# A change to a kernel

A Trainium2 kernel in raw Bass. Each change is traced through the code before it is run; then its result is given, and at the end why.

## The inputs

From the reference program:

~~~python
D_MODEL = 1024
BATCH = 1
SEQ = 1024
DEPTH = 1
HEAD_DIM = 64
Q_BLOCK = 128
CONV_WIDTH = 3
CONV_CH = 256
DSA_HEADS = 4
IDX_HEADS = 4
IDX_DIM = 64
DSA_TOPK_MAX = 256
FOX_HEADS = 4
SWA_HEADS = 4
SWA_KV_HEADS = 2
WINDOW = 128
N_BRANCH = 4
BRANCH_WIDTH = 256
D_FF = -(-8 * D_MODEL // (3 * 256)) * 256
RMS_EPS = 1e-6
N_MOD = 6
IN_SIZES = (
    CONV_CH, CONV_CH, CONV_CH,
    DSA_HEADS * HEAD_DIM, HEAD_DIM, HEAD_DIM,
    IDX_HEADS * IDX_DIM, IDX_DIM, IDX_HEADS,
    FOX_HEADS * HEAD_DIM, FOX_HEADS * HEAD_DIM, FOX_HEADS * HEAD_DIM, FOX_HEADS,
    SWA_HEADS * HEAD_DIM, SWA_KV_HEADS * HEAD_DIM, SWA_KV_HEADS * HEAD_DIM,
    N_BRANCH * D_MODEL,
)
IN_WIDTH = sum(IN_SIZES)
kernel_name = "hybrid_gated_parallel_mixers"
_drawn_inputs = setup_inputs
def setup_inputs(seed: int = 0) -> dict:
    key = jax.random.key(seed)
    ks = jax.random.split(key, 16)
    nrm = lambda k, shape, s: jax.random.normal(k, shape, jnp.float32) * s
    return {
        "x": nrm(ks[0], (BATCH, SEQ, D_MODEL), 1.0),
        "c": nrm(ks[1], (BATCH, D_MODEL), 1.0),
        "w_ada": nrm(ks[2], (DEPTH, D_MODEL, N_MOD * D_MODEL), 0.5 * D_MODEL ** -0.5),
        "b_ada": nrm(ks[3], (DEPTH, N_MOD * D_MODEL), 0.02),
        "norm_g": 1.0 + nrm(ks[4], (DEPTH, 4, D_MODEL), 0.05),
        "w_in": nrm(ks[5], (DEPTH, D_MODEL, IN_WIDTH), D_MODEL ** -0.5),
        "conv_w": nrm(ks[6], (DEPTH, CONV_WIDTH, CONV_CH), CONV_WIDTH ** -0.5),
        "fox_bias": 2.0 + nrm(ks[7], (DEPTH, FOX_HEADS), 0.5),
        "swa_sinks": nrm(ks[8], (DEPTH, SWA_HEADS), 0.5),
        "w_branch": nrm(ks[9], (DEPTH, N_BRANCH, BRANCH_WIDTH, D_MODEL), BRANCH_WIDTH ** -0.5),
        "w_o": nrm(ks[10], (DEPTH, D_MODEL, D_MODEL), D_MODEL ** -0.5),
        "w_gate": nrm(ks[11], (DEPTH, D_MODEL, D_FF), D_MODEL ** -0.5),
        "w_up": nrm(ks[12], (DEPTH, D_MODEL, D_FF), D_MODEL ** -0.5),
        "w_down": nrm(ks[13], (DEPTH, D_FF, D_MODEL), D_FF ** -0.5),
    }
def setup_inputs(seed=0):
    import zlib
    import numpy as np
    out = dict(_drawn_inputs(seed))
    spreads = {}
    factors = {'fox_bias': 2.905, 'swa_sinks': 8.0}
    for name, (base, spread) in spreads.items():
        noise = np.random.default_rng([zlib.crc32(name.encode()), seed]).standard_normal(out[name].shape)
        drawn = base * np.exp(spread * noise) if base else spread * noise
        out[name] = __import__('jax').numpy.asarray(drawn.astype(out[name].dtype))
    for name, factor in factors.items():
        out[name] = (out[name] * factor).astype(out[name].dtype)
    return out
~~~

## The kernel

This version passes the check below. Parts that the changes do not touch are left out, as marked.

~~~python
from contextlib import ExitStack, contextmanager
import concourse.bass as bass
from concourse import mybir
F32 = mybir.dt.float32
F32R = mybir.dt.float32r
BF16 = mybir.dt.bfloat16
ALU = mybir.AluOpType
ACT = mybir.ActivationFunctionType
P = 128
D = 1024
L = 1024
KT = D // P
TT = L // P
HALF = 512
HD = 64
HEADS = 4
BW = 256
BT = BW // P
FF = -(-8 * D // (3 * 256)) * 256
FT = FF // P
FG = FT // 2
TOPK = min(256, L // 4)
KB0 = TOPK // P
WINDOW = 128
EPS = 1e-6
SCORE_ROUNDS, SWA_ROUNDS = 3, (5, 7)
BIG = 1e30
TAKEN = -3e38
VD, VF, VS, VWI, VFF = 0, 64, 320, 448, 452
VN = 456
T_IDX, T_CONV, T_FOX, T_SWA, T_AFS = 0, 3, 9, 13, 16
T_DSA = T_AFS + 3 * KT
T_GD = T_DSA + 2
T_WO = T_GD + KT
T_WO2 = T_WO + KT
T_FFN = T_WO2 + KT
GT = (KT + BT) * P
FFN_AT = (0, 1, 3, 5)
FFN_AHEAD = ((1,), (2, 3), (4, 5), (6,))
U_FOX, U_SWA, U_DSA = 0, HEADS * TT, HEADS * TT + TT
O_FOX, O_SWA, O_DSA = 0, 2 * TT, 3 * TT
MIX0 = 1
class Order:
    def __init__(self, eng, sem):
        self.eng, self.sem, self.base, self.k = eng, sem, 0, 0
    def mark(self, ins):
        ins.then_inc(self.sem, 1)
        self.k += 1
    def wait(self):
        self.eng.wait_ge(self.sem, self.base + self.k)
    def then_wait(self, ins):
        self.mark(ins)
        self.wait()
    @contextmanager
    def loop(self, n, per):
        start = self.base + self.k
        with self.eng.Fori(0, n) as i:
            self.base, self.k = start + i * per, 0
            yield i
            assert self.k == per, (self.k, per)
        self.base, self.k = start + n * per, 0
def build(nc, x, w_z, w_v, w_gates, w_o, w_ffn, w_ada, cols, rows, per_head, consts, window_bias, distance, out):
    with ExitStack() as ctx:
        def sb(name, shape, dt=F32):
            return ctx.enter_context(nc.sbuf_tensor(name, shape, dt))
        def sem(name):
            return ctx.enter_context(nc.semaphore(name))
# ... lines 68 to 98 left out
        ps = ctx.enter_context(nc.psum_tensor("ps", [P, 8, HALF], F32))
        ya_dram = nc.dram_tensor("ya_dram", (P, BT, L), F32, kind="Internal").ap()
        key_dram = nc.dram_tensor("key_dram", (HD, 2, L), F32, kind="Internal").ap()
        mix_dram = nc.dram_tensor("mix_dram", (P, KT, L), F32, kind="Internal").ap()
# ... lines 103 to 132 left out
        def y_hi(buf):
            return y_t[:, buf, 0]
        def y_lo(buf):
            return y_t[:, buf, 1]
# ... lines 137 to 155 left out
        rows_of = [slice(0, HD), slice(HD, P)]
        def lo_halves(T):
            return 2 * sum(t < T for t in stack_order)
        s_pack = sem("s_pack")
# ... lines 160 to 182 left out
        s_zf = sem("s_zf")
        s_z_lo = sem("s_z_lo")
# ... lines 185 to 240 left out
        def group_of(u):
            kind, b, h = units[u]
            if kind == "fox":
                return O_FOX + h // 2 * TT + TT - 1 - b, h % 2 == 0, h % 2 == 1
            if kind == "swa":
                return O_SWA + b, True, True
            return O_DSA + TT - 1 - b, h == 0, h == HEADS - 1
        def group_bank(u):
            return ps[:, 2 + group_of(u)[0] % 2, :]
        def group_turned(u, y):
            kind, b, h = units[u]
            src = group_bank(u)[:, BW:2 * BW].rearrange("p (c n) -> p c n", c=BT)
            q = slice(b * P, (b + 1) * P)
            if kind == "fox":
                return y[:, h // 2, q], src[:, 0]
            return y[:, :, q], src
        def window_cols(ap, b):
            v = ap.rearrange("p (h n) -> p h n", h=HEADS)
            return v[:, :, P:2 * P] if b == 0 else v
        def logits_ps(u):
            return ps[:, 4 + 2 * (u % 2):6 + 2 * (u % 2), :].rearrange("p a n -> p (a n)")
        def z_dest(T, half):
            c = slice(half * HALF, (half + 1) * HALF)
            if T < T_FOX:
                return z[:, (0, 1, 2, 3, 0, 2)[T - T_CONV], c], 1.0
            if T < T_AFS:
                return z[:, T - T_SWA, c], HD ** -0.5 if T < T_SWA + 2 else 1.0
            assert False, T
        def wo_place(T):
            dt, half = (T - T_WO) % KT, int(T >= T_WO2)
            return dt, half, 6 * half + dt % 2
        def o_banks(t):
            b = 6 if t > TT // 2 and t % 2 else 4
            return ps[:, b:b + 2, :]
        def stack_scale(T):
            return HD ** -0.5 if stacks[T][0] == "q" and T >= T_FOX else 1.0
        def stack_parts(T):
            _, hi, lo = stacks[T]
            return list(zip(rows_of, hi, lo))
        def score_units(n):
            every = [(b, h) for b in range(KB0, TT) for h in range(HEADS)]
            last = 2 * (T_FOX - T_CONV) - 5
            upto = [len(every) * max(m, 0) // last for m in range(last + 1)] + [len(every)] * 5
            return [(i, *every[i]) for i in range(upto[n - 1] if n else 0, upto[n])]
        def gate_tiles(T):
            return T_AFS <= T < T_DSA or T_GD <= T < T_WO
        def width(T):
            return GT if gate_tiles(T) else D
# ... lines 289 to 292 left out
        def _(sp):
# ... lines 294 to 296 left out
            def ada_load(n, chunk, k):
                if n >= 3:
                    sp.wait_ge(s_ada_used, n - 2)
                sp.dma_start(ada_raw[n % 3], w_ada[chunk, k]).then_inc(s_ada[n % 3], 16)
            def tile_load(T, src, i=0, step=0):
                if T >= 2:
                    sp.wait_ge(s_w_lo, T - 1 + i * step)
                sp.dma_start(raw[:, T % 2, 0:src.shape[-1]], src).then_inc(s_raw[T % 2], 16)
            def x_load(t):
                sp.dma_start(xs[:, t], x[t * P:(t + 1) * P, :]).then_inc(s_xt[t], 16)
# ... lines 307 to 315 left out
            for T in range(T_AFS):
                tile_load(T, w_z[T])
                if T == T_CONV + 2:
                    sp.wait_ge(s_z_lo, lo_halves(T_CONV))
                    for i, place in enumerate((stacks[T_IDX + 2][1][1], stacks[T_IDX + 2][2][1])):
                        sp.dma_start(key_dram[:, i, :], place[rows_of[1]].bitcast(F32)).then_inc(s_key_out, 16)
                if T == T_FOX:
                    for ch in range(BT):
                        sp.wait_ge(s_conv, ch + 1)
                        sp.dma_start(ya_dram[:, ch, :], pt[ch]).then_inc(s_ya_out, 16)
            sp.wait_ge(s_moved[T_FOX + 1], 32)
            sp.dma_start(region_d[:, :], window_bias).then_inc(s_table, 16)
            for j in range(2):
# ... lines 329 to 348 left out
            for k in range(KT):
                for j in range(4):
                    ada_load(2 * KT + 4 * k + j, 2 + j, k)
                T = T_GD + 2 + k
# ... lines 353 to 371 left out
        def _(pe):
            def product(o, a_hi, a_lo, m_hi, m_lo, first, last):
                pe.matmul(o, a_hi, m_hi, start=first, stop=False)
                pe.matmul(o, a_hi, m_lo, start=False, stop=False)
                return pe.matmul(o, a_lo, m_hi, start=False, stop=last)
            def tile_half(o, slot, half, k0=0, n=KT, m_hi=h_hi, m_lo=h_lo, ready=None):
                for k in range(n):
                    if ready is not None:
                        pe.wait_ge(ready, k + 1)
                    w = slice((k0 + k) * P, (k0 + k + 1) * P)
                    c = slice(half * HALF, (half + 1) * HALF)
                    mm = product(o, w_t[:, slot, 0, w], w_t[:, slot, 1, w], m_hi[:, k, c], m_lo[:, k, c],
                                 k == 0, k == n - 1)
                return mm
            def turn_x(t):
                pe.wait_ge(s_norm, t + 1)
                if t >= 2:
                    pe.wait_ge(s_hval, 2 * (t - 1))
                for k in range(KT):
                    mm = pe.transpose(ps[:, 2 * (t % 2) + k // 4, (k % 4) * P:(k % 4 + 1) * P],
                                      xs[:, t, k * P:(k + 1) * P], ident)
                mm.then_inc(s_ht, 1)
            def norm_x1(t):
                pe.wait_ge(s_norm, TT + t + 1)
                pe.wait_ge(s_hval, 2 * TT + max(t - 1, 0))
                if t >= 2:
                    pe.wait_ge(s_hval_act, t - 1)
                for k in range(KT):
                    mm = pe.matmul(ps[:, 2 * (t % 2) + k // 4, (k % 4) * P:(k % 4 + 1) * P],
                                   x1[:, t, k * P:(k + 1) * P], diag[:, t % 2, :], start=True, stop=True)
                mm.then_inc(s_ht, 1)
            pe.wait_ge(s_pack, 48)
            for c in range(2):
                pe.wait_ge(s_ada_used, (c + 1) * KT)
                for k in range(KT):
                    mm = pe.matmul(ps[:, 5, c * KT + k:c * KT + k + 1], ada_sum1[:, c, k * P:(k + 1) * P],
                                   ones[:, 0:1], start=True, stop=True)
            mm.then_inc(s_mod, 1)
            def token_major(t):
                pe.wait_ge(s_h, 2 * (t + 1))
                if t >= 2:
                    pe.wait_ge(s_vn, t - 1)
                c = slice(t * P, (t + 1) * P)
                for k in range(KT):
                    if t == 0 and k == KT // 2:
                        pe.wait_ge(s_vw_lo[1], 1)
                    mm = product(ps[:, 4 + t % 2, 0:VN], h_hi[:, k, c], h_lo[:, k, c], vw_hi[:, k, :],
                                 vw_lo[:, k, :], k == 0, k == KT - 1)
                mm.then_inc(s_v, 1)
# ... lines 421 to 428 left out
            token_major(TT - 1)
            def z_half(T, half):
                e = 2 * T + half
                if half == 0:
                    pe.wait_ge(s_w_lo, T + 1)
                if e >= 2:
                    pe.wait_ge(s_zf, e - 1)
                if T - 1 in stacks:
                    pe.wait_ge(s_z_lo, lo_halves(T - 1) + half + 1)
                tile_half(ps[:, half, :], T % 2, half).then_inc(s_z, 1)
            def z_group(T0, n):
                for T in range(T0, T0 + n):
                    z_half(T, 0)
                    z_half(T, 1)
            def wo_tile(T):
                _, half, bank = wo_place(T)
                pe.wait_ge(s_w_lo, T + 1)
                pe.wait_ge(s_zf, 2 * (T - (T > T_WO)))
                tile_half(ps[:, bank, :], T % 2, half, ready=s_mix_lo if T == T_WO else None).then_inc(s_z, 2)
            def stack_product(o, Tq, keys_of, head, q, k):
                i = head % 2
                keys, keys_lo = keys_of
                queries, hi_rows = stacks[Tq][1][i], rows_of[i]
                pe.matmul(o, queries[:, q], keys[i][:, k], start=True, stop=False)
                return pe.matmul(o, queries[hi_rows, q], keys_lo[hi_rows, k], start=False, stop=True)
            pe.wait_ge(s_hval, 2 * TT)
            z_group(T_IDX, T_CONV - T_IDX)
            for n in range(2 * (T_FOX - T_CONV)):
                z_half(T_CONV + n // 2, n % 2)
                for r, b, h in score_units(n):
                    if r == 0:
                        pe.wait_ge(s_z_lo, lo_halves(T_CONV))
                        for T in range(T_IDX, T_CONV):
                            pe.wait_ge(s_moved[T], 32)
# ... lines 463 to 471 left out
            def forget_sums(h0):
                for j in range(2):
                    pe.wait_ge(s_fu, h0 + j + 1)
                    if h0 == 0:
                        pe.wait_ge(s_relu, r)
                    for c in range(2):
                        mm = pe.matmul(ps[:, 4 + 2 * j + c, :], minus, lg[j][:, c * HALF:(c + 1) * HALF],
                                       start=True, stop=True)
                    mm.then_inc(s_fp, 1)
            def logits(u):
                kind, b, h = units[u]
                if u >= 2:
                    pe.wait_ge(s_lg, u - 1)
                o = logits_ps(u)
                q = slice(b * P, (b + 1) * P)
                if kind == "swa":
                    for hh in range(HEADS):
                        pp = slice((hh // 2) * HD, (hh // 2 + 1) * HD)
                        c0 = 0 if b else P
                        mm = pe.matmul(o[:, hh * 2 * P + c0:(hh + 1) * 2 * P], z[pp, hh % 2, q],
                                       z[pp, 2, (b - 1) * P + c0:(b + 1) * P], start=True, stop=True)
                else:
                    if u == U_DSA + 2:
                        pe.wait_ge(s_moved[T_DSA + 1], 32)
                    if kind == "fox":
                        Tq, keys_of = T_FOX + h // 2, fox_keys[h // 2]
                    else:
                        Tq, keys_of = T_DSA + h // 2, dsa_keys
                    masked = kind == "fox" or b < KB0
                    for c0 in range(0, (b + 1) * P, HALF):
                        c1 = min(c0 + HALF, (b + 1) * P)
                        here = masked and c1 == (b + 1) * P
                        mm = stack_product(o[:, c0:c1], Tq, keys_of, h, q, slice(c0, c1))
                        if here:
                            mm = pe.matmul(o[:, q], ident_b[:, :], tri_b[:, :], start=False, stop=True,
                                           skip_group_check=True)
                mm.then_inc(s_logit, 1)
            def turn(u):
                kind, b, h = units[u]
                if u in (U_FOX, U_DSA):
                    pe.wait_ge(s_z_lo, lo_halves(T_SWA if u == U_FOX else T_GD))
                pe.wait_ge(s_exp, u + 1)
                if u >= 1:
# ... lines 515 to 521 left out
            def values(u):
                kind, b, h = units[u]
                g, first, last = group_of(u)
                pe.wait_ge(s_pt, u + 1)
                if first and g >= 2:
                    pe.wait_ge(s_of, g - 1)
                bank = group_bank(u)
                if kind == "swa":
                    cs = (0, 1) if b else (1,)
                    parts = [(hh, [(2 * hh + c, b - 1 + c, VS + hh // 2 * HD) for c in cs]) for hh in range(HEADS)]
                elif kind == "fox":
                    parts = [(h % 2, [(c, c, VF + h * HD) for c in range(b + 1)])]
                else:
                    parts = [(h, [(c, c, VD) for c in range(b + 1)])]
                for col, terms in parts:
                    for n, (c, block_, v0) in enumerate(terms):
                        mm = pe.matmul(bank[:, col * HD:(col + 1) * HD], pt[u % 2][:, c * P:(c + 1) * P],
                                       vn[:, block_, v0:v0 + HD], start=n == 0, stop=n == len(terms) - 1)
                mm.then_inc(s_pv, 1)
            def turn_out(u):
                g, _, last = group_of(u)
                if not last:
                    return
                pe.wait_ge(s_y_tok, g + 1)
                for c in range(1 if units[u][0] == "fox" else BT):
                    mm = pe.transpose(group_bank(u)[:, BW + c * P:BW + (c + 1) * P],
                                      y_tok[g % 2][:, c * P:(c + 1) * P], ident)
                mm.then_inc(s_turned, 1)
            def attention(u0, n):
                end = u0 + n
                logits(u0)
                logits(u0 + 1)
                for u in range(u0, end):
                    if u + 2 < end:
                        logits(u + 2)
                    turn(u)
                    if u - 2 >= u0:
                        turn_out(u - 2)
                    if u > u0:
                        values(u - 1)
                turn_out(end - 2)
                values(end - 1)
                turn_out(end - 1)
            z_group(T_FOX, 2)
            forget_sums(0)
            z_group(T_FOX + 2, 2)
            pe.wait_ge(s_forget, 2)
            for T in (T_FOX, T_FOX + 2):
                pe.wait_ge(s_moved[T], 32)
            attention(U_FOX, 2 * TT)
            pe.wait_ge(s_pt, 2 * TT)
            z_group(T_SWA, 1)
            forget_sums(2)
            z_group(T_SWA + 1, 2)
            pe.wait_ge(s_forget, 4)
            pe.wait_ge(s_zf, 2 * T_AFS)
            for T in (T_FOX + 1, T_FOX + 3):
                pe.wait_ge(s_moved[T], 32)
            attention(U_FOX + 2 * TT, 2 * TT + TT)
            pe.wait_ge(s_pt, U_DSA)
            pe.wait_ge(s_of, O_DSA)
            def gate_pairs(T0, buf):
                with pe.Fori(0, KT // 2) as i:
                    for j in range(2):
                        pe.wait_ge(s_w_lo, i * 2 + (T0 + j + 1))
                        for half in range(2):
                            pe.wait_ge(s_zf, i * 4 + (2 * (T0 + j) + half - 1))
                            slot = (T0 + j) % 2
                            tile_half(ps[:, half, :], slot, half)
                            tile_half(ps[:, 2 + half, :], slot, half, KT, BT, y_hi(buf), y_lo(buf)) \
                                .then_inc(s_z, 1)
            pe.wait_ge(s_ya, 1)
            gate_pairs(T_AFS, 0)
            gate_pairs(T_AFS + KT, 1)
            pe.wait_ge(s_ys, 1)
            gate_pairs(T_AFS + 2 * KT, 0)
            z_group(T_DSA, T_GD - T_DSA)
            pe.wait_ge(s_moved[T_DSA], 32)
            pe.wait_ge(s_key_in, 64)
            attention(U_DSA, HEADS * TT)
            pe.wait_ge(s_pt, U_DSA + HEADS * TT)
            pe.wait_ge(s_of, O_DSA + TT)
            gate_pairs(T_GD, 1)
            pe.wait_ge(s_ada_used, 6 * KT)
            for j, chunk in ((0, 0), (1, 3)):
                for c in range(2):
                    mm = pe.matmul(ps[:, 4 + 2 * j + c, :], ones, ada_sum2[:, chunk, c * HALF:(c + 1) * HALF],
                                   start=True, stop=True)
            pe.wait_ge(s_zf, 2 * T_WO)
            for c in range(2):
                for k in range(KT):
                    mm = pe.matmul(ps[:, 3, c * KT + k:c * KT + k + 1], ada_sum2[:, 1 + c, k * P:(k + 1) * P],
                                   ones[:, 0:1], start=True, stop=True)
            mm.then_inc(s_mod, 1)
            for T in range(T_WO, T_WO2):
                wo_tile(T)
            pe.wait_ge(s_mod, 4)
            def turn_o(t):
                if t >= 1:
                    pe.wait_ge(s_x1, t if t <= TT // 2 else t - 1)
                for k in range(KT):
                    mm = pe.transpose(o_banks(t)[:, k // 4, (k % 4) * P:(k % 4 + 1) * P],
                                      z[:, k, t * P:(t + 1) * P], ident)
                mm.then_inc(s_ot, 1)
            for dt in range(KT):
                wo_tile(T_WO2 + dt)
                if dt == 0:
                    pe.wait_ge(s_zf, 2 * T_WO2)
                if dt % 2 == 0:
                    turn_o(dt // 2)
                elif dt >= 3:
                    norm_x1((dt - 3) // 2)
            pe.wait_ge(s_zf, 2 * T_FFN)
            turn_o(TT // 2)
            turn_o(TT // 2 + 1)
# ... lines 637 to 641 left out
            with pe.Fori(0, FG) as i:
                for j in range(4):
                    f, up = j // 2, j % 2
                    pe.wait_ge(s_w_lo, i * 6 + (T_FFN + FFN_AT[j] + 1))
                    for half in range(2):
                        if j == 0 and half == 1:
                            pe.wait_ge(s_h, 4 * TT)
                        if f:
# ... lines 650 to 666 left out
        def _(act):
            order = Order(act, act_order)
            def split_hi(T, i=0, step=0, n=None):
                act.wait_ge(s_raw[T % 2], 16 * (T // 2 + 1) + i * (8 * step))
                if T >= 2:
                    act.wait_ge(s_z, 2 * (T - 1) + i * (2 * step))
                n = n or width(T)
                act.activation(w_t[:, T % 2, 0, 0:n], raw[:, T % 2, 0:n], ACT.Copy).then_inc(s_w_hi, 1)
            def z_half(T, half):
                if half == 0:
                    split_hi(T + 1)
                act.wait_ge(s_z, 2 * T + half + 1)
                if T in stacks:
                    c = slice(half * HALF, (half + 1) * HALF)
                    if T == T_FOX and half == 0:
                        act.wait_ge(s_conv, BT)
                    if T == T_FOX + 2 and half == 0:
                        act.wait_ge(s_key_out, 32)
                    for rows_, dst, _ in stack_parts(T):
                        ins = act.activation(dst[rows_, c], ps[rows_, half, :], ACT.Copy, scale=stack_scale(T))
                    ins.then_inc(s_zf, 1)
                    return
                if T == T_CONV + 4 and half == 0:
                    act.wait_ge(s_prod, 1)
                if T == T_CONV + 5 and half == 0:
                    act.wait_ge(s_prod, 2)
                dst, scale = z_dest(T, half)
                act.activation(dst, ps[:, half, :], ACT.Copy, scale=scale).then_inc(s_zf, 1)
            def z_group(T0, n):
                for T in range(T0, T0 + n):
                    z_half(T, 0)
                    z_half(T, 1)
            def h_hi_part(v):
                t, kh = (v // 2) % TT, v % 2
                if v < 2 * TT:
                    act.wait_ge(s_hval, v + 1)
                else:
                    act.wait_ge(s_hval_act if kh else s_hval, t + 1 + (0 if kh else 2 * TT))
                act.activation(h_hi[:, 4 * kh:4 * kh + 4, t * P:(t + 1) * P],
                               h_tmp[:, kh * HALF:(kh + 1) * HALF].rearrange("p (k n) -> p k n", k=4),
                               ACT.Copy).then_inc(s_h_hi, 1)
            def square_sum(src, col, squares):
                order.then_wait(act.activation(squares, src, ACT.Square, accum_out=stat[:, col:col + 1]))
            def banks(b):
                return ps[:, b:b + 2, :].rearrange("p a n -> p (a n)")
            def roots(c0, c1, s):
                act.activation(root[:, c0:c1], stat[:, c0:c1], ACT.Sqrt, scale=1.0 / D,
                               bias=eps[:, 0:1]).then_inc(s, 1)
# ... lines 715 to 717 left out
            def vw_hi_half(i):
                act.wait_ge(s_rawv[i], 16)
                act.activation(vw_hi_flat[:, vw_half[i]], raw_v[:, vw_half[i]], ACT.Copy).then_inc(s_vw_hi, 1)
            def x_root(t):
                act.wait_ge(s_xt[t], 16)
                square_sum(xs[:, t], t, banks(6))
                roots(t, t + 1, s_root)
            def v_out(t):
                act.wait_ge(s_v, t + 1)
                act.activation(vn[:, t, :], ps[:, 4 + t % 2, 0:VN], ACT.Copy).then_inc(s_vn, 1)
# ... lines 728 to 745 left out
            act.activation(lf[:, 1, :], lf[:, 1, :], ACT.Ln, bias=ones[:, 0:1]).then_inc(s_fln, 1)
            z_group(T_IDX, T_CONV - T_IDX)
            for half in range(2 * (T_FOX - T_CONV)):
                z_half(T_CONV + half // 2, half % 2)
                for r, b, h in score_units(half):
                    n = (b + 1) * P
                    act.wait_ge(s_s, r + 1)
                    if r >= 2:
                        act.wait_ge(s_score, r - 1)
                    act.activation(lg[r % 2][:, 0:n], logits_ps(r)[:, 0:n], ACT.Relu).then_inc(s_relu, 1)
            z_group(T_FOX, T_SWA - T_FOX)
            def group_hi(u):
                g, _, last = group_of(u)
                if not last or units[u][0] == "swa":
                    return
                act.wait_ge(s_turned, g + 1)
                dst, src = group_turned(u, y_hi(1))
                act.activation(dst, src, ACT.Copy).then_inc(s_o_hi, 1)
            def exponentials(u):
                kind, b, h = units[u]
                g, first, _ = group_of(u)
                s = u % 2
                act.wait_ge(s_neg, u + 1)
                if first and g >= 4:
                    act.wait_ge(s_y_tok, g - 3)
                if kind == "swa":
                    w = window_cols(lg[s], b)
                    for hh in range(HEADS):
                        act.activation(w[:, hh], w[:, hh], ACT.Exp, bias=neg[:, s, hh:hh + 1],
                                       accum_out=den[:, g % 4, hh:hh + 1])
                    act.activation(sink_e[:, u % 4, :], sink_e[:, u % 4, :], ACT.Exp).then_inc(s_exp, 1)
                else:
                    w = lg[s][:, 0:(b + 1) * P]
                    col = h % 2 if kind == "fox" else h
                    act.activation(w, w, ACT.Exp, bias=neg[:, s, 0:1],
                                   accum_out=den[:, g % 4, col:col + 1]).then_inc(s_exp, 1)
            def attention(u0, n):
                end = u0 + n
                exponentials(u0)
                for u in range(u0, end):
                    kind, b, h = units[u]
                    if u + 1 < end:
                        exponentials(u + 1)
                    act.wait_ge(s_t, u + 1)
                    if u >= u0 + 2:
                        act.wait_ge(s_pv, u - 1)
                    bank = ps[:, 0:2, :].rearrange("p a n -> p (a n)")
                    if kind == "swa":
                        dst, src = window_cols(pt[u % 2], b), window_cols(bank, b)
                    else:
                        dst, src = pt[u % 2][:, 0:(b + 1) * P], bank[:, 0:(b + 1) * P]
                    act.activation(dst, src, ACT.Copy).then_inc(s_pt, 1)
                    if u >= u0 + 2:
                        group_hi(u - 2)
                group_hi(end - 2)
                group_hi(end - 1)
            act.wait_ge(s_ya_out, 16 * BT)
            attention(U_FOX, 2 * TT)
            z_group(T_SWA, T_AFS - T_SWA)
            attention(U_FOX + 2 * TT, 2 * TT + TT)
            act.wait_ge(s_ya_in, 16 * BT)
            act.activation(y_hi(0), ya_back[:, :, :], ACT.Copy).then_inc(s_ya_hi, 1)
            def gate_pairs(T0, m0):
                with act.Fori(0, KT // 2) as i:
                    for j in range(2):
                        T = T0 + j
                        split_hi(T + 1, i, 2, GT)
                        for half in range(2):
                            act.wait_ge(s_z, i * 4 + (2 * T + half + 1))
                            act.wait_ge(s_mix, i * 4 + (MIX0 + m0 + 2 * j + half))
                            act.activation(sig, ps[:, half, :], ACT.Sigmoid)
                            act.activation(prj, ps[:, 2 + half, :], ACT.Copy).then_inc(s_zf, 1)
            gate_pairs(T_AFS, 0)
            act.activation(y_hi(0), y_s, ACT.Copy).then_inc(s_ys_hi, 1)
            gate_pairs(T_AFS + KT, 2 * KT)
            gate_pairs(T_AFS + 2 * KT, 4 * KT)
            z_group(T_DSA, T_GD - T_DSA)
            attention(U_DSA, HEADS * TT)
            gate_pairs(T_GD, 6 * KT)
            for dt in range(KT):
                act.wait_ge(s_mix, MIX0 + 6 * KT + 2 * (dt + 1))
                act.activation(h_hi[:, dt], z[:, dt], ACT.Copy).then_inc(s_mix_hi, 1)
            def wo_tile(T):
                split_hi(T + 1)
                dt, half, bank = wo_place(T)
                act.wait_ge(s_z, 2 * T + 2)
                act.activation(z[:, dt, half * HALF:(half + 1) * HALF], ps[:, bank, :], ACT.Copy).then_inc(s_zf, 2)
            def o_root(t):
                act.wait_ge(s_ot, t + 1)
                square_sum(o_banks(t).rearrange("p a n -> p (a n)"), TT + t, ys[0])
                roots(TT + t, TT + t + 1, s_oroot)
            def x1_root(t):
                act.wait_ge(s_x1, t + 1)
                square_sum(x1[:, t], 2 * TT + t, ys[0])
                roots(2 * TT + t, 2 * TT + t + 1, s_root)
            def h_values(t):
                act.wait_ge(s_ht, TT + t + 1)
                act.wait_ge(s_h, 2 * (TT + t))
                for kk in range(KT // 2, KT):
                    ins = act.activation(h_tmp[:, kk * P:(kk + 1) * P],
                                         ps[:, 2 * (t % 2) + 1, (kk - KT // 2) * P:(kk - KT // 2 + 1) * P],
                                         ACT.Identity, scale=mod_col[:, 3, kk:kk + 1], bias=mod_col[:, 2, kk:kk + 1])
                ins.then_inc(s_hval_act, 1)
            def second_h(t):
                h_values(t)
                h_hi_part(2 * (TT + t))
                h_hi_part(2 * (TT + t) + 1)
# ... lines 853 to 869 left out
            def ffn_group(i, last):
                def split(m):
                    T = T_FFN + m
                    act.wait_ge(s_raw[T % 2], 16 * (T // 2 + 1) + i * 48)
                    if m in (2, 4):
                        dst = y_hi(1)[:, m // 2 - 1, :]
                    else:
                        j = {0: 0, 1: 1, 3: 2, 5: 3, 6: 4}[m]
                        act.wait_ge(s_z, i * 8 + (2 * (T_FFN + j) - 2))
                        dst = w_t[:, (T_FFN + j) % 2, 0, 0:D]
                    act.activation(dst, raw[:, T % 2, 0:D], ACT.Copy).then_inc(s_w_hi, 1)
# ... lines 881 to 906 left out
        def _(pool):
            order = Order(pool, pool_order)
            pool.memset(eps[:, :], EPS).then_inc(s_mix, 1)
            def split_lo(T, i=0, step=0, n=None):
                n = n or width(T)
                pool.wait_ge(s_w_hi, T + 1 + i * step)
                pool.tensor_tensor(w_t[:, T % 2, 1, 0:n], raw[:, T % 2, 0:n],
                                   w_t[:, T % 2, 0, 0:n].bitcast(F32), ALU.subtract).then_inc(s_w_lo, 1)
            def h_lo_part(v):
                pool.wait_ge(s_h_hi, v + 1)
                t, kh = (v // 2) % TT, v % 2
                at = (slice(None), slice(4 * kh, 4 * kh + 4), slice(t * P, (t + 1) * P))
                pool.tensor_tensor(h_lo[at], h_tmp[:, kh * HALF:(kh + 1) * HALF].rearrange("p (k n) -> p k n", k=4),
                                   h_hi[at].bitcast(F32), ALU.subtract).then_inc(s_h, 1)
# ... lines 921 to 929 left out
            def stack_moves(T):
                kind, hi, lo = stacks[T]
                if kind == "k":
                    pool.wait_ge(s_zf, 2 * T + 2)
                    moves = [(hi[i], hi[i], i) for i in range(2)]
                else:
                    pool.wait_ge(s_z_lo, lo_halves(T) + 2)
                    moves = [(hi[0], lo[0], 0), (hi[1], lo[1], 1)] if kind == "q" else [(p, p, 0) for p in (hi[0], lo[0])]
                for dst, src, i in moves:
                    pool.dma_start(dst[rows_of[1 - i]], src[rows_of[i]]).then_inc(s_moved[T], 16)
# ... lines 940 to 943 left out
            def gate_pairs(T0, first):
                with order.loop(KT // 2, 0 if first else 4) as i:
                    for j in range(2):
                        T = T0 + j
                        split_lo(T + 1, i, 2, GT)
                        for half in range(2):
                            c = slice(half * HALF, (half + 1) * HALF)
                            pool.wait_ge(s_zf, i * 4 + (2 * T + half + 1))
                            mix = z[:, i * 2 + j, c]
                            if first:
                                pool.tensor_tensor(mix, sig, prj, ALU.mult).then_inc(s_mix, 1)
                            else:
                                order.then_wait(pool.tensor_tensor(sig, sig, prj, ALU.mult))
                                pool.tensor_tensor(mix, mix, sig, ALU.add).then_inc(s_mix, 1)
# ... lines 958 to 986 left out
            def ffn_group(i, last):
                def split(m):
                    T = T_FFN + m
                    pool.wait_ge(s_w_hi, i * 6 + (T + 1))
                    if m in (2, 4):
                        hi, lo = y_hi(1)[:, m // 2 - 1, :], y_lo(1)[:, m // 2 - 1, :]
                    else:
                        slot = (T_FFN + {0: 0, 1: 1, 3: 2, 5: 3, 6: 4}[m]) % 2
                        hi, lo = w_t[:, slot, 0, 0:D], w_t[:, slot, 1, 0:D]
                    pool.tensor_tensor(lo, raw[:, T % 2, 0:D], hi.bitcast(F32), ALU.subtract).then_inc(s_w_lo, 1)
# ... lines 997 to 1013 left out
        def _(dve):
# ... lines 1015 to 1018 left out
            def ada(n, k, dst):
                dve.wait_ge(s_ada[n % 3], 16 * (n // 3 + 1))
                src, s = ada_raw[n % 3], silu_c[:, k:k + 1]
                if k == 0:
                    ins = dve.tensor_scalar(dst, src, s, None, ALU.mult)
                else:
                    dve.wait_ge(s_ada_used, n - (0 if n < 2 * KT else 3))
                    ins = dve.scalar_tensor_tensor(dst, src, s, dst, ALU.mult, ALU.add)
                ins.then_inc(s_ada_used, 1)
            def normed_x(t):
                dve.wait_ge(s_root, t + 1)
                order.then_wait(dve.reciprocal(rstd[:, t:t + 1], root[:, t:t + 1]))
                dve.tensor_scalar(xs[:, t], xs[:, t], rstd[:, t:t + 1], None, ALU.mult).then_inc(s_norm, 1)
# ... lines 1032 to 1036 left out
            def mod_columns(at, i, g):
                dve.tensor_tensor(mod_col[:, i, :], at[:, 0:KT], bias_col[i], ALU.add)
                order.then_wait(dve.tensor_tensor(mod_col[:, i + 1, :], at[:, KT:2 * KT], bias_col[i + 1], ALU.add))
                return dve.scalar_tensor_tensor(mod_col[:, i + 1, :], mod_col[:, i + 1, :], 1.0, g, ALU.add, ALU.mult)
# ... lines 1041 to 1043 left out
            def make_diag(t, col):
                if t >= 2:
                    dve.wait_ge(s_ht, TT + t - 1)
                dve.tensor_scalar(diag[:, t % 2, :], ident, rstd[:, col:col + 1], None, ALU.mult) \
                   .then_inc(s_norm, 1)
# ... lines 1049 to 1078 left out
            order.then_wait(dve.scalar_tensor_tensor(lf[:, 2, :], lf[:, 0, :], 0.0, lf[:, 1, :], ALU.min,
                                                     ALU.subtract))
            def stack_lo_half(T, half):
                c = slice(half * HALF, (half + 1) * HALF)
                dve.wait_ge(s_zf, 2 * T + half + 1)
                if T == T_FOX + 1 and half == 0:
                    dve.wait_ge(s_moved[T_FOX], 32)
                for rows_, hi, lo in stack_parts(T):
                    ins = dve.scalar_tensor_tensor(lo[rows_, c], ps[rows_, half, :], stack_scale(T),
                                                   hi[rows_, c].bitcast(F32), ALU.mult, ALU.subtract)
                ins.then_inc(s_z_lo, 1)
            def stack_lo(T):
                for half in range(2):
                    stack_lo_half(T, half)
            for T in range(T_IDX, T_CONV):
                stack_lo(T)
            def top_k(blocks, n):
                order.wait()
                for b in blocks:
                    rounds_done[b] += n
                with dve.Fori(0, n):
                    for i, b in enumerate(blocks):
                        dve.max(top8[:, i, :], sc_at[b])
                    dve.drain()
                    for i, b in enumerate(blocks):
                        dve.match_replace(sc_at[b], top8[:, i, :], sc_at[b], TAKEN)
                    dve.drain()
# ... lines 1106 to 1125 left out
            for c in range(BT):
                dve.wait_ge(s_zf, 2 * (T_CONV + 2 * c + 2))
                dve.tensor_tensor(conv_z[:, 2:L + 2], z[:, 2 * c], z[:, 2 * c + 1], ALU.mult).then_inc(s_prod, 1)
                dve.wait_ge(s_prod, c + 1)
# ... lines 1130 to 1134 left out
            for c in range(BT):
                dve.wait_ge(s_zf, 2 * (T_CONV + 5 + c))
                dve.tensor_tensor(pt[c], pt[c], z[:, 2 * c], ALU.mult).then_inc(s_conv, 1)
            def forget_spread(h0):
                for j in range(2):
                    spread = lg[j].rearrange("p (t n) -> p t n", t=TT)
                    dve.tensor_tensor(spread, upper.unsqueeze(1).broadcast_to((P, TT, P)),
                                      fe[:, :, h0 + j:h0 + j + 1].broadcast_to((P, TT, P)), ALU.mult) \
                       .then_inc(s_fu, 1)
            def forget_sums(h0):
                for j in range(2):
                    dve.wait_ge(s_fp, h0 + j + 1)
                    for b in range(TT):
                        src = ps[:, 4 + 2 * j + b // 4, (b % 4) * P:(b % 4 + 1) * P]
                        dst = forget[:, j, b * P:(b + 1) * P]
                        if b == 0:
                            ins = dve.tensor_copy(dst, src)
                        else:
                            ins = dve.tensor_scalar(dst, src, forget[:, j, b * P - 1:b * P], None, ALU.add)
                        if b < TT - 1:
                            order.then_wait(ins)
                    ins.then_inc(s_forget, 1)
                dve.wait_ge(s_forget, h0 + 2)
            def dsa_bias(u):
                _, b, h = units[u]
                n = (b + 1) * P
                slope = 2.0 ** -(HEADS + 1 + h)
                dist = region_d[:, L - n:L]
                if b < KB0:
                    order.mark(dve.tensor_scalar(spare[:, 0:n], dist, slope, None, ALU.mult))
                else:
                    order.mark(dve.scalar_tensor_tensor(spare[:, 0:n], dist, slope, sc_at[b], ALU.mult, ALU.add))
# ... lines 1167 to 1182 left out
            def group_lo(u):
                kind, b, h = units[u]
                g, _, last = group_of(u)
                if not last:
                    return
                if kind == "swa":
                    dve.wait_ge(s_turned, g + 1)
                    dst, src = group_turned(u, y_s)
                    dve.tensor_copy(dst, src).then_inc(s_of, 1)
                else:
                    dve.wait_ge(s_o_hi, (g if kind == "fox" else g - TT) + 1)
                    dst, src = group_turned(u, y_lo(1))
                    hi, _ = group_turned(u, y_hi(1))
                    dve.tensor_tensor(dst, src, hi.bitcast(F32), ALU.subtract).then_inc(s_of, 1)
            def biased(u):
                kind, b, h = units[u]
                s, w = u % 2, (b + 1) * P
                o = logits_ps(u)
                dve.wait_ge(s_logit, u + 1)
                if u >= 2:
                    dve.wait_ge(s_t, u - 1)
                if kind == "swa":
                    for hh in range(HEADS):
                        ins = dve.tensor_tensor_reduce(
                            window_cols(lg[s], b)[:, hh], window_cols(o, b)[:, hh],
                            window_cols(region_d[:, :], b)[:, hh], 1.0, TAKEN, ALU.add, ALU.max,
                            mx[:, s, hh:hh + 1])
                    ins.then_inc(s_lg, 1)
                    dve.wait_ge(s_lg, u + 1)
                    order.then_wait(dve.tensor_tensor(mx[:, s, :], mx[:, s, :], sinks, ALU.max))
                    order.then_wait(dve.tensor_scalar(neg[:, s, :], mx[:, s, :], -1.0, None, ALU.mult))
                    dve.tensor_tensor(sink_e[:, u % 4, :], sinks, neg[:, s, :], ALU.add).then_inc(s_neg, 1)
                    return
                if kind == "dsa":
                    order.wait()
                bias = spare[:, 0:w] if kind == "dsa" else forget[:, h % 2, 0:w]
                dve.tensor_tensor_reduce(lg[s][:, 0:w], o[:, 0:w], bias, 1.0, TAKEN, ALU.add, ALU.max,
                                         mx[:, s, 0:1]).then_inc(s_lg, 1)
                dve.wait_ge(s_lg, u + 1)
                dve.tensor_scalar(neg[:, s, 0:1], mx[:, s, 0:1], -1.0, None, ALU.mult).then_inc(s_neg, 1)
            def attention(u0, n):
                end = u0 + n
                dsa = units[u0][0] == "dsa"
                if dsa:
                    dsa_bias(u0)
                biased(u0)
                for u in range(u0, end):
                    if u + 1 < end:
                        if dsa:
                            dsa_bias(u + 1)
                        biased(u + 1)
                    if u >= u0 + 2:
                        group_norm(u - 2)
                    if u >= u0 + 3:
                        group_lo(u - 3)
                group_norm(end - 2)
                group_lo(end - 3)
                group_norm(end - 1)
                group_lo(end - 2)
                group_lo(end - 1)
            forget_spread(0)
            for T in range(T_FOX, T_SWA):
                stack_lo(T)
                if T == T_FOX + 1:
                    forget_sums(0)
            attention(U_FOX, 2 * TT)
            dve.wait_ge(s_t, 2 * TT)
            forget_spread(2)
            top_k([KB0], SWA_ROUNDS[0])
            forget_sums(2)
            top_k([KB0], SWA_ROUNDS[1])
            dve.wait_ge(s_table, 16)
            attention(U_FOX + 2 * TT, 2 * TT + TT)
            top_k(range(KB0, TT), rounds - rounds_done[KB0])
            top_k(range(KB0 + 1, TT), rounds - rounds_done[TT - 1])
            assert all(n == rounds for n in rounds_done.values())
            for b in range(KB0, TT):
                order.mark(dve.tensor_scalar(sc_at[b], sc_at[b], TAKEN / 2, -BIG, ALU.is_gt, ALU.mult))
            for T in range(T_DSA, T_GD):
                stack_lo(T)
            order.wait()
            dve.wait_ge(s_table, 32)
            dve.wait_ge(s_spill, 16 * KT)
            attention(U_DSA, HEADS * TT)
            for k in range(KT):
                for j in range(4):
                    ada(2 * KT + 4 * k + j, k, ada_sum2[:, j])
            for dt in range(KT):
                dve.wait_ge(s_mix_hi, dt + 1)
                dve.tensor_tensor(h_lo[:, dt], z[:, dt], h_hi[:, dt].bitcast(F32), ALU.subtract).then_inc(s_mix_lo, 1)
            dve.wait_ge(s_rows, 64)
            dve.wait_ge(s_mod, 3)
            for j in range(2):
# ... lines 1276 to 1299 left out
            def y_norm(t):
                dve.wait_ge(s_yroot, t + 1)
                order.then_wait(dve.reciprocal(rstd[:, t:t + 1], root[:, t:t + 1]))
                dve.scalar_tensor_tensor(z[:, t], z[:, t], rstd[:, t:t + 1], g_row[1], ALU.mult, ALU.mult) \
                   .then_inc(s_y_norm, 1)
            def ffn_group(i, last):
# ... lines 1306 to 1311 left out
                for q in range(2 * TT):
# ... lines 1313 to 1315 left out
                    dve.tensor_tensor(dst, ps[:, 4 + q % 4, :], dst, ALU.add).then_inc(s_yf, 1)
                    if last and c and t >= 1:
                        y_norm(t - 1)
            with dve.Fori(0, FG - 1) as i:
# ... lines 1320 to 1325 left out
def _host():
    import numpy as np
    i, j = np.arange(P)[:, None], np.arange(P)[None, :]
    f = np.float32
    consts = np.stack([(i == j).astype(f), np.where(j <= i, 0, -BIG).astype(f), (i <= j).astype(f),
                       np.ones((P, P), f), -np.ones((P, P), f)], 1)
    j = np.arange(2 * P)[None, :]
    dist = i - j + P
    window = np.stack([np.where((dist >= 0) & (dist < WINDOW), -(2.0 ** -(h + 1)) * dist, -BIG)
                       for h in range(HEADS)], 1).astype(f).reshape(P, HEADS * 2 * P)
    distance = -(i + (L - P) - np.arange(L)[None, :]).astype(f)
    return consts, window, distance
def kernel(x, c, w_ada, b_ada, norm_g, w_in, conv_w, fox_bias, swa_sinks, w_branch, w_o, w_gate, w_up, w_down):
# ... lines 1339 to 1349 left out
    def span(a, n=P):
        return list(range(a, a + n))
    def tile(w, columns):
        return w[:, columns].reshape(-1, P, len(columns)).transpose(1, 0, 2).reshape(P, -1)
# ... lines 1354 to 1376 left out
    def column(v):
        return v.reshape(KT, P).T
# ... lines 1379 to 1390 left out
    for name, a in feeds.items():
        a = np.ascontiguousarray(a)
        arrays[f"in_{name}"] = a
        args[name] = nc.dram_tensor(f"in_{name}", a.shape, mybir.dt.from_np(a.dtype), kind="ExternalInput").ap()
    args["out"] = nc.dram_tensor("out", (L, D), F32, kind="ExternalOutput").ap()
# ... lines 1396 to 1399 left out
~~~

## The check

Each version is built for the chip and then run in the instruction-level simulator with its race detector on. The run must end, and the outputs must be finite and agree with the reference within bounds. A version can fail by a data race, a semaphore race, a deadlock, NaN or inf, wrong values, a read of memory that it has not written, or a refusal by the build. The simulator fills memory that was never written with NaN and refuses most reads of bytes that still belong to an earlier tile.

## Change 1, to the kernel above

~~~diff
--- before.py
+++ after.py
@@ -436,10 +436,11 @@
                 if T - 1 in stacks:
                     pe.wait_ge(s_z_lo, lo_halves(T - 1) + half + 1)
                 tile_half(ps[:, half, :], T % 2, half).then_inc(s_z, 1)
-            def z_group(T0, n):
+            def z_group(T0, n, but_one=False):
                 for T in range(T0, T0 + n):
                     z_half(T, 0)
-                    z_half(T, 1)
+                    if not (but_one and T == T0 + n - 1):
+                        z_half(T, 1)
             def wo_tile(T):
                 _, half, bank = wo_place(T)
                 pe.wait_ge(s_w_lo, T + 1)
@@ -549,8 +550,6 @@
                 mm.then_inc(s_turned, 1)
             def attention(u0, n):
                 end = u0 + n
-                logits(u0)
-                logits(u0 + 1)
                 for u in range(u0, end):
                     if u + 2 < end:
                         logits(u + 2)
@@ -564,19 +563,26 @@
                 turn_out(end - 1)
             z_group(T_FOX, 2)
             forget_sums(0)
-            z_group(T_FOX + 2, 2)
+            z_group(T_FOX + 2, 2, True)
             pe.wait_ge(s_forget, 2)
             for T in (T_FOX, T_FOX + 2):
                 pe.wait_ge(s_moved[T], 32)
+            pe.wait_ge(s_z_lo, lo_halves(T_SWA - 1))
+            logits(U_FOX)
+            logits(U_FOX + 1)
+            z_half(T_SWA - 1, 1)
             attention(U_FOX, 2 * TT)
             pe.wait_ge(s_pt, 2 * TT)
             z_group(T_SWA, 1)
             forget_sums(2)
-            z_group(T_SWA + 1, 2)
+            z_group(T_SWA + 1, 2, True)
             pe.wait_ge(s_forget, 4)
-            pe.wait_ge(s_zf, 2 * T_AFS)
             for T in (T_FOX + 1, T_FOX + 3):
                 pe.wait_ge(s_moved[T], 32)
+            logits(U_FOX + 2 * TT)
+            logits(U_FOX + 2 * TT + 1)
+            z_half(T_AFS - 1, 1)
+            pe.wait_ge(s_zf, 2 * T_AFS)
             attention(U_FOX + 2 * TT, 2 * TT + TT)
             pe.wait_ge(s_pt, U_DSA)
             pe.wait_ge(s_of, O_DSA)
@@ -595,9 +601,12 @@
             gate_pairs(T_AFS + KT, 1)
             pe.wait_ge(s_ys, 1)
             gate_pairs(T_AFS + 2 * KT, 0)
-            z_group(T_DSA, T_GD - T_DSA)
+            z_group(T_DSA, T_GD - T_DSA, True)
             pe.wait_ge(s_moved[T_DSA], 32)
             pe.wait_ge(s_key_in, 64)
+            logits(U_DSA)
+            logits(U_DSA + 1)
+            z_half(T_GD - 1, 1)
             attention(U_DSA, HEADS * TT)
             pe.wait_ge(s_pt, U_DSA + HEADS * TT)
             pe.wait_ge(s_of, O_DSA + TT)
@@ -692,10 +701,11 @@
                     act.wait_ge(s_prod, 2)
                 dst, scale = z_dest(T, half)
                 act.activation(dst, ps[:, half, :], ACT.Copy, scale=scale).then_inc(s_zf, 1)
-            def z_group(T0, n):
+            def z_group(T0, n, but_one=False):
                 for T in range(T0, T0 + n):
                     z_half(T, 0)
-                    z_half(T, 1)
+                    if not (but_one and T == T0 + n - 1):
+                        z_half(T, 1)
             def h_hi_part(v):
                 t, kh = (v // 2) % TT, v % 2
                 if v < 2 * TT:
@@ -753,7 +763,7 @@
                     if r >= 2:
                         act.wait_ge(s_score, r - 1)
                     act.activation(lg[r % 2][:, 0:n], logits_ps(r)[:, 0:n], ACT.Relu).then_inc(s_relu, 1)
-            z_group(T_FOX, T_SWA - T_FOX)
+            z_group(T_FOX, T_SWA - T_FOX, True)
             def group_hi(u):
                 g, _, last = group_of(u)
                 if not last or units[u][0] == "swa":
@@ -781,7 +791,6 @@
                                    accum_out=den[:, g % 4, col:col + 1]).then_inc(s_exp, 1)
             def attention(u0, n):
                 end = u0 + n
-                exponentials(u0)
                 for u in range(u0, end):
                     kind, b, h = units[u]
                     if u + 1 < end:
@@ -799,9 +808,13 @@
                         group_hi(u - 2)
                 group_hi(end - 2)
                 group_hi(end - 1)
+            exponentials(U_FOX)
+            z_half(T_SWA - 1, 1)
             act.wait_ge(s_ya_out, 16 * BT)
             attention(U_FOX, 2 * TT)
-            z_group(T_SWA, T_AFS - T_SWA)
+            z_group(T_SWA, T_AFS - T_SWA, True)
+            exponentials(U_FOX + 2 * TT)
+            z_half(T_AFS - 1, 1)
             attention(U_FOX + 2 * TT, 2 * TT + TT)
             act.wait_ge(s_ya_in, 16 * BT)
             act.activation(y_hi(0), ya_back[:, :, :], ACT.Copy).then_inc(s_ya_hi, 1)
@@ -819,7 +832,9 @@
             act.activation(y_hi(0), y_s, ACT.Copy).then_inc(s_ys_hi, 1)
             gate_pairs(T_AFS + KT, 2 * KT)
             gate_pairs(T_AFS + 2 * KT, 4 * KT)
-            z_group(T_DSA, T_GD - T_DSA)
+            z_group(T_DSA, T_GD - T_DSA, True)
+            exponentials(U_DSA)
+            z_half(T_GD - 1, 1)
             attention(U_DSA, HEADS * TT)
             gate_pairs(T_GD, 6 * KT)
             for dt in range(KT):
@@ -1223,9 +1238,6 @@
             def attention(u0, n):
                 end = u0 + n
                 dsa = units[u0][0] == "dsa"
-                if dsa:
-                    dsa_bias(u0)
-                biased(u0)
                 for u in range(u0, end):
                     if u + 1 < end:
                         if dsa:
@@ -1242,7 +1254,10 @@
                 group_lo(end - 1)
             forget_spread(0)
             for T in range(T_FOX, T_SWA):
-                stack_lo(T)
+                stack_lo_half(T, 0)
+                if T == T_SWA - 1:
+                    biased(U_FOX)
+                stack_lo_half(T, 1)
                 if T == T_FOX + 1:
                     forget_sums(0)
             attention(U_FOX, 2 * TT)
@@ -1252,17 +1267,21 @@
             forget_sums(2)
             top_k([KB0], SWA_ROUNDS[1])
             dve.wait_ge(s_table, 16)
+            biased(U_FOX + 2 * TT)
             attention(U_FOX + 2 * TT, 2 * TT + TT)
             top_k(range(KB0, TT), rounds - rounds_done[KB0])
             top_k(range(KB0 + 1, TT), rounds - rounds_done[TT - 1])
             assert all(n == rounds for n in rounds_done.values())
             for b in range(KB0, TT):
                 order.mark(dve.tensor_scalar(sc_at[b], sc_at[b], TAKEN / 2, -BIG, ALU.is_gt, ALU.mult))
-            for T in range(T_DSA, T_GD):
-                stack_lo(T)
+            stack_lo(T_DSA)
+            stack_lo_half(T_GD - 1, 0)
             order.wait()
             dve.wait_ge(s_table, 32)
             dve.wait_ge(s_spill, 16 * KT)
+            dsa_bias(U_DSA)
+            biased(U_DSA)
+            stack_lo_half(T_GD - 1, 1)
             attention(U_DSA, HEADS * TT)
             for k in range(KT):
                 for j in range(4):
~~~

### Trace

**Step 1. The diff, hunk by hunk.**
- PE `z_group`: new flag `but_one` skips half 1 of the last tile (bank 1, `s_z`).
- PE `attention`: loses `logits(u0)` and `logits(u0 + 1)` (banks 4-7, `s_logit`).
- PE, FOX call: half (12,1) moves behind a new `s_z_lo` wait and `logits(0)`, `logits(1)`.
- PE, second call: half (15,1) moves behind `logits(16)` and `logits(17)`; the `s_zf` wait for 32 moves behind it.
- PE, DSA call: half (T_GD-1,1) moves behind `logits(40)` and `logits(41)`.
- ACT: the same flag; the first `exponentials` of each attention (`lg`, `den`, `s_exp`) goes before the held-back half.
- DVE: the first `biased` (`lg[0]`, `mx`, `neg`, `s_lg`, `s_neg`) leaves `attention`. It goes between the `stack_lo` halves of tile 12, before `attention(16..)`, and, with `dsa_bias`, between the halves of tile T_GD-1.

Constants: T_FOX=9, T_SWA=13, T_AFS=16, T_DSA=40, T_GD=42, U_DSA=40.

**Step 2. Does every half still run once, in the same order on each engine?**
PE, FOX: (9,0) to (11,1), (12,0), then (12,1) explicitly. ACT: the same list, (12,1) after `exponentials(U_FOX)`. DVE: (12,0), `biased(U_FOX)`, (12,1). The second group is 13, 14, (15,0), then (15,1); the third is (40,0), (40,1), (41,0), then (41,1). `split_hi(T + 1)` sits under `half == 0`, so it is issued as before. Counts of `s_z`, `s_zf` and `s_z_lo` at each half are unchanged, and each has one incrementing engine here. `logits`, `exponentials` and `biased` of each u0 run once, still in order of u.

**Step 3. Can the first crossing deadlock?**
After (12,0), PE waits `s_forget` 2, `s_moved[9]`, `s_moved[11]` and `s_z_lo` at `lo_halves(12)`. DVE gives `s_forget` at T=10 and all halves through tile 11 before it reaches tile 12. The moves of tile 11, a key tile, need `s_zf` 2*11+2 = 24, which ACT gives before (12,0). PE issues both logits. DVE does (12,0) after `s_zf` 25, then `biased(0)` on `s_logit` 1. ACT's `exponentials(0)` gets `s_neg` 1, then ACT waits `s_z` 26, which PE raises after `logits(1)` without needing ACT's exp. DVE's (12,1) follows on `s_zf` 26.
PE (12,1) itself waits `s_zf` 24 and `s_z_lo` at `lo_halves(11)+2`, both already met. No cycle appears in these lines. The caller order on Pool is left out.

**Step 4. Are the operands of logits 0 and 1 complete?**
These units use heads 0 and 1 of FOX: queries from tile 9, keys from `fox_keys[0]`. The hi copies are covered by the two `s_moved` waits. `keys_lo` is written by DVE, not moved for a "k" stack; the skipped (12,1) would have carried the wait for tile 11's second lo half. The added `pe.wait_ge(s_z_lo, lo_halves(T_SWA - 1))` supplies exactly that.

**Step 5. Banks at the first crossing.**
Logits 0 and 1 write banks 4-5 and 6-7. `forget_sums` used 4-7, and DVE's reads end before `s_forget` 2. Half (12,1) writes bank 1, previously read for half 23; `s_zf` 24 and `s_z_lo` cover both readers. ACT and DVE read bank 1 in turn, because `stack_lo_half` waits `2 * T + half + 1`. The next writer of banks 0-1 is `turn(0)`, behind `s_z_lo` at `lo_halves(T_SWA)`, which includes (12,1). The Trainium skill's PSUM page says two engines must not use one bank and quadrant at once; these waits keep them apart.

**Step 6. Could `biased(0)` or `exponentials(0)` overwrite something live?**
`lg[0]` held the forget spread, read by PE; DVE waited `s_fp` in `forget_sums(0)` at T=10, so those reads ended. ACT's exponential now precedes `s_ya_out`, but it writes `lg` and `den`, whereas the DRAM store reads `pt`; the first `pt` write stays behind the wait. Tile 12's hi and lo keys must survive the whole first attention for heads 2 and 3, so its late half cannot share space with `lg`.

**Step 7. Second crossing.**
PE: (15,0), `s_forget` 4, `s_moved[10]` and `s_moved[12]`, then logits 16 and 17 with `s_lg` 15 and 16, already given by units 14 and 15. Lo keys of tile 12 were awaited at `turn(0)`. The delayed `s_zf` 32 was also a fence for SWA operands in `z` and for banks 0-1: logits 16 and 17 are FOX and touch neither, and the wait still stands before `attention`.
DVE: `s_table`, then `biased(16)` with `s_logit` 17 and `s_t` 15. ACT: `exponentials(16)` wants `s_y_tok` 5 for g=8; the first attention gave eight. Then (15,1) waits `s_z` 32, which PE issues after `logits(17)`. DVE has no stack half there to hold anything up. This crossing runs through.

**Step 8. Third crossing.**
PE needs `s_moved[40]` and `s_key_in` 64. Moves of tile 40 need both its lo halves, given by `stack_lo(T_DSA)`. DVE then does (41,0), the `order`, table and spill waits, `dsa_bias(40)`, `biased(40)`, (41,1). `biased` for DSA calls `order.wait()` after the mark on `spare`. ACT's `exponentials(40)` wants `s_y_tok` 21 for g=24, and 24 groups are done. PE's (41,1) needs `s_zf` 82 and `s_z_lo` through tile 40, both met.
Is tile 41 read too early? Units 40 and 41 are h=0 and h=1, so `T_DSA + h // 2` is 40; unit 42 waits `s_moved[T_DSA + 1]`. Banks: gates used 0-3, logits 4-7; `turn(40)` waits `lo_halves(T_GD)`.

**Step 9. Remaining doubt at the third crossing.**
`s_spill`, `s_table` 32 and `s_key_in` now stand ahead of (41,1) on DVE or PE. Should any producer wait on tile 41's last half, a cycle would follow. Those producers are left out. The Pool call order that gives `s_moved[40]` is left out too.
As for buffers, `spare` and `lg[0]` are written before tile 41's second lo half. Previously the tile's moves, awaited only at unit 42, could overlap those writes, so the lo scratch and these buffers had to be distinct. Tile 41's hi queries live on through the attention.

**Step 10. Weighing.**
No visible count, bank or buffer breaks. The riskiest new access is PE's early read of tile 11's lo keys in `logits(U_FOX)`, closed by the added `s_z_lo` wait at `lo_halves(T_SWA - 1)`. The remaining risk is a deadlock through unseen SP or Pool ordering around `s_key_in` or `s_spill`. The forecast is a pass.

Verdict before the run: it passes the check (chance of passing: 82 in 100).

### Result

The version passed the check.

## Why change 1 passed

A near version failed with a data race:

~~~text
RaceCondition: Single-core race (core 0)
READ(stack_a_49) without proper synchronization with prior op WRITE(stack_a_49) which is DVE instruction #211, but this READ is only synchronized with DVE instructions through #210.
Prior Instruction I-7066 : DVE TensorScalarPtr wait:S[s_zf]>=24 out=[dt.float32r@stack_a_49_set+2560:[[4096, 64], [1, 512]]] in=[dt.float32@ps_set+512:[[4096, 64], [1, 512]], 1, dt.float32@y_t_set+5632:[[8192, 64], [1, 512]]] op0=AluOpType.mult reverse0=False op1=AluOpType.subtract reverse1=False apply_transpose=False is_tensor_scalar_addr=False is_scalar_tensor_tensor=True is_tensor_tensor_scan=False negate_second_output=False 
[cut]
~~~

From that version to this one:

~~~diff
--- before.py
+++ after.py
@@ -568,4 +568,5 @@
             for T in (T_FOX, T_FOX + 2):
                 pe.wait_ge(s_moved[T], 32)
+            pe.wait_ge(s_z_lo, lo_halves(T_SWA - 1))
             logits(U_FOX)
             logits(U_FOX + 1)
~~~

The weakest place is `logits(U_FOX)` moved ahead of `z_half(T_SWA - 1, 1)`. That half used to carry `pe.wait_ge(s_z_lo, lo_halves(T - 1) + half + 1)` for the second lo half of tile 11. With only half 0 of tile 12 before the logits, PE has waited for tile 11's first lo half alone. `s_moved[T_FOX + 2]` does not help if tile 11 is a "k" stack, as its use there suggests: those moves copy `hi[i]` after `s_zf`. `stack_product` reads `keys_lo`, and the group formula `TT - 1 - b` puts b = 7 first, so all 1024 keys are read.

The near version lacked only `pe.wait_ge(s_z_lo, lo_halves(T_SWA - 1))`. Its message names a DVE write with `wait:S[s_zf]>=24`: 2*11+1+1 = 24, so it is tile 11, half 1. The read was synchronized through #210, not #211, which fits a wait on half 0 only. The reader is cut from the message; it is likely a PE matmul of the first logits. The rule comes from code and message: a read on one engine of what another engine wrote must be ordered behind that write, as here by a wait for a semaphore value that its writer's increment completes.

At the other two crossings, tile 12's lo halves were awaited in `turn`, and units 40 and 41 read only tile 40's queries.

On a chip. No chip run of this version is shown, and a pass in the simulator leaves that open.

The trace in hindsight. The forecast was right. Step 4 decided it: it named the wait that the postponed half would have carried and the added line that replaces it, and the near run confirms exactly that pair of halves. Step 9 left open whether a producer behind `s_spill`, `s_key_in` or `s_table` waits on tile 41's last half, and steps 3 and 9 the Pool call order; the run ended, so none of these deadlocks in the simulator. The buffer placement in steps 6 and 9 (tile 12's late half against `lg`, tile 41's lo scratch against `spare` and `lg[0]`) rested on inference from left-out allocations; the race-free run bears it out for the checker.

To carry over. When a consumer is moved ahead of a postponed instruction on the same engine, list the waits inside that postponed instruction and check that each one the consumer relied on is issued before it.
